# A change to a kernel

A Trainium2 kernel in Tile. Each change is traced through the code before it is run; then its result is given, and at the end why.

## The inputs

From the reference program:

~~~python
D_MODEL = 1024
BATCH = 1
SEQ = 1024
DEPTH = 1
N_MIXERS = 2
FNET_GROUPS = 8
FNET_GROUP_DIM = D_MODEL // FNET_GROUPS
DIFF_HEADS = 8
DK = D_MODEL // (2 * DIFF_HEADS)
DV = 2 * DK
QK_WIDTH = DIFF_HEADS * 2 * DK
V_WIDTH = DIFF_HEADS * DV
Q_BLOCK = 128
ALIBI_MAX_BIAS = 8.0
D_FF = 2816
CONV_WIDTH = 3
LN_EPS = 1e-5
ALPHA = (2.0 * DEPTH) ** 0.25
BETA = (8.0 * DEPTH) ** -0.25
kernel_name = "hybrid_fnet_diffattn_encoder"
_drawn_inputs = setup_inputs
def setup_inputs(seed: int = 0) -> dict:
    key = jax.random.key(seed)
    keys = iter(jax.random.split(key, 64))
    def nrm(shape, scale):
        return jax.random.normal(next(keys), shape, jnp.float32) * scale
    def gain(n):
        return 1.0 + nrm((n,), 0.02)
    d = {}
    d["x"] = nrm((BATCH, SEQ, D_MODEL), 1.0)
    d["c"] = nrm((BATCH, D_MODEL), 1.0)
    def ada(prefix):
        d[prefix + "ada_w"] = nrm((D_MODEL, 6 * D_MODEL), 0.5 * D_MODEL ** -0.5)
        d[prefix + "ada_b"] = nrm((6 * D_MODEL,), 0.01)
    def ln(name):
        d[name + "_g"] = gain(D_MODEL)
        d[name + "_b"] = nrm((D_MODEL,), 0.01)
    def ffn(prefix):
        d[prefix + "ffn_w_up"] = nrm((D_MODEL, 2 * D_FF), BETA * D_MODEL ** -0.5)
        d[prefix + "ffn_conv_w"] = nrm((CONV_WIDTH, 2 * D_FF), CONV_WIDTH ** -0.5)
        d[prefix + "ffn_conv_b"] = nrm((2 * D_FF,), 0.01)
        d[prefix + "ffn_w_down"] = nrm((D_FF, D_MODEL), BETA * D_FF ** -0.5)
    ada("l0_")
    d["l0_fnet_w_out"] = nrm((D_MODEL, D_MODEL), BETA * D_MODEL ** -0.5)
    ln("l0_ln_mix")
    ffn("l0_")
    ln("l0_ln_ffn")
    ada("l1_")
    w_qk = nrm((D_MODEL, 2 * QK_WIDTH), D_MODEL ** -0.5)
    w_v = nrm((D_MODEL, V_WIDTH), BETA * D_MODEL ** -0.5)
    d["l1_attn_w_in"] = jnp.concatenate([w_qk, w_v], axis=1)
    d["l1_attn_lambda_q1"] = nrm((DK,), 0.1)
    d["l1_attn_lambda_k1"] = nrm((DK,), 0.1)
    d["l1_attn_lambda_q2"] = nrm((DK,), 0.1)
    d["l1_attn_lambda_k2"] = nrm((DK,), 0.1)
    d["l1_attn_subln_g"] = gain(DV)
    d["l1_attn_w_out"] = nrm((V_WIDTH, D_MODEL), BETA * V_WIDTH ** -0.5)
    ln("l1_ln_mix")
    ffn("l1_")
    ln("l1_ln_ffn")
    return d
def setup_inputs(seed=0):
    import zlib
    import numpy as np
    out = dict(_drawn_inputs(seed))
    spreads = {}
    factors = {'l0_ada_b': 8.0,
     'l0_ln_mix_g': 7.338,
     'l0_ln_mix_b': 14.852,
     'l0_ffn_conv_b': 64.0,
     'l0_ln_ffn_g': 8.004,
     'l0_ln_ffn_b': 16.336,
     'l0_ffn_w_up': 3.813,
     'l0_ffn_conv_w': 3.782,
     'l0_ffn_w_down': 3.751}
    for name, (base, spread) in spreads.items():
        noise = np.random.default_rng([zlib.crc32(name.encode()), seed]).standard_normal(out[name].shape)
        drawn = base * np.exp(spread * noise) if base else spread * noise
        out[name] = __import__('jax').numpy.asarray(drawn.astype(out[name].dtype))
    for name, factor in factors.items():
        out[name] = (out[name] * factor).astype(out[name].dtype)
    return out
~~~

## The kernel

This version passes the check below. Parts that the changes do not touch are left out, as marked.

~~~python
import math
from contextlib import ExitStack, nullcontext
import concourse.bass as bass
import concourse.tile as tile
from concourse import mybir
from concourse._compat import with_exitstack
F32 = mybir.dt.float32
F32R = mybir.dt.float32r
AF = mybir.ActivationFunctionType
ALU = mybir.AluOpType
MS = bass.MemoryType
S = 1024
D = 1024
F = 2816
NB = F // 128
KT = D // 128
ALPHA = 2.0 ** 0.25
EPS = 1e-5
HALF_DC = 0.5 * S / math.sqrt(S * 128.0)
ON_POOL = frozenset((
    "ve2",
))
IN_NAMES = (
    "x", "xm", "c", "ada_w", "ada_b", "ada_b2", "ada_bc", "w_ab", "w_ny", "mix_g", "mix_b", "w_up", "cw",
    "w_down", "ffn_g", "ffn_b", "dft_seq", "dft_ch", "alt", "ny_mask", "ident",
)
@with_exitstack
def encoder_layer(ctx: ExitStack, tc: tile.TileContext, I, out: bass.AP):
    nc = tc.nc
    act, dve, pool, pe, sp = nc.scalar, nc.vector, nc.gpsimd, nc.tensor, nc.sync
    cp = ctx.enter_context(tc.tile_pool(name="cp", bufs=1))
    sm = ctx.enter_context(tc.tile_pool(name="sm", bufs=6))
    big = ctx.enter_context(tc.tile_pool(name="big", bufs=1))
    dram = ctx.enter_context(tc.tile_pool(name="dram", bufs=1, space=MS.DRAM))
    def slot(i, shape, dt, name):
        return big.tile([128] + list(shape), dt, tag=f"s{i}", name=name)
    x1d = dram.tile([S, D], F32, name="x1d")
    gd = dram.tile([NB, 128, S], F32, name="gd")
    def split(hi, lo, src, eng=None):
        act.activation(hi, src, AF.Copy)
        (eng or dve).tensor_tensor(lo, src, hi, ALU.subtract)
    def E(name):
        return pool if name in ON_POOL else dve
    mhalf = cp.tile([128, 1], F32, name="mhalf")
    pool.memset(mhalf, -0.5)
    ccol = cp.tile([128, KT], F32, name="ccol")
    sp.dma_start(ccol, I["c"])
    pairs = ((0, 4), (2, 6), (1, 5), (3, 7))
    xt = [None] * 8
    stage_c1 = []
    def c1_load(n):
        while len(stage_c1) < n:
            i = len(stage_c1)
            r = slot(36 + i, [2, 512], F32, f"c1raw{i}")
            sp.dma_start(r, I["dft_seq"][i])
            stage_c1.append(r)
    for pr in pairs:
        for t in pr[::-1]:
            xt[t] = slot(t, [D], F32, f"x{t}")
            sp.dma_start(xt[t], I["x"][128 * t : 128 * t + 128, :])
    c1_load(3)
    sel = cp.tile([128, 4, 128], F32, tag="sel", name="sel")
    pool.memset(sel, 0.0)
    for i in range(4):
        pool.memset(sel[32 * i : 32 * i + 1, i, :], 1.0)
    ca = cp.tile([128, KT], F32, name="ca")
    act.activation(ca, ccol, AF.Silu)
    cb = cp.tile([128, KT, 32], F32, name="cb")
    dve.tensor_copy(cb, ca.unsqueeze(2).broadcast_to([128, KT, 32]))
    ps = ctx.enter_context(tc.tile_pool(name="ps", bufs=1, space=MS.PSUM))
    def bank(i, name, shape=(512,)):
        return ps.tile([128] + list(shape), F32, tag=f"b{i}", name=name)
    n_x = [5]
    def xbank(name):
        n_x[0] += 1
        return bank(n_x[0] % 8, name)
    mod_r = {}
    n_aw = [0]
    AW = {1: (31, 32, 33, 34, 35, 47), 2: (31, 32, 33, 44), 0: (31, 32, 33, 44), 3: (31, 32, 33, 44),
          4: (31, 32, 33, 4, 5), 5: (31, 32, 28, 29)}
    def ada_load(sec, part=0, parts=1):
        n = 1024 // parts
        abt = cp.tile([128, 256], F32, tag="abt", bufs=2, name=f"abt{sec}_{part}")
        sp.dma_start(abt[:, : n // 4], I["ada_b"][sec] if parts == 1 else I["ada_b2"][sec, part])
        ws = []
        c0 = 1024 * sec + n * part
        for i in range(KT // parts):
            sl = AW[sec]
            w = slot(sl[(i if sec in (4, 5) else n_aw[0]) % len(sl)], [parts, n], F32, f"aw{sec}_{part}_{i}")
            n_aw[0] += 1
            rows = I["ada_w"][128 * parts * i : 128 * parts * (i + 1), c0 : c0 + n]
            sp.dma_start(w, rows.rearrange("(k p) n -> p k n", p=128))
            ws += [w[:, k, :] for k in range(parts)]
        return abt, ws, n // 4, f"{sec}_{part}"
    pms = {}
    adab = cp.tile([128, 6, 8], F32, name="adab")
    sp.dma_start(adab, I["ada_bc"].rearrange("s p k -> p s k"))
    def ada_mm(sec, loaded, col=None, bk=7, plus=0.0, c0=0, kts=range(KT)):
        abt, ws, q, nm = loaded
        if kts[0] == 0:
            pms[sec] = bank(bk, f"ada{nm}", (q,))
        pm = pms[sec]
        for kt in kts:
            for g in range(4):
                pe.matmul(pm[32 * g : 32 * g + 32, :], cb[:, kt, :], ws[kt][:, q * g : q * g + q],
                          start=(kt == 0), stop=(kt == KT - 1), tile_position=(0, 32 * g))
        if kts[-1] != KT - 1:
            return
        if col is not None:
            act.activation(abt[:, :q], pm, AF.Copy)
        else:
            dve.tensor_tensor(abt[:, :q], pm, abt[:, :q], ALU.add)
        mod_r[sec] = abt
        if col is not None:
            nb_ = q // 128
            pt = bank(7, f"adat{nm}", (nb_, 128))
            for b in range(nb_):
                pe.transpose(pt[:, b, :], abt[:, 128 * b : 128 * b + 128], ident)
            dst, src = col.rearrange("p (i b) -> p i b", b=nb_), pt.rearrange("p b (i r) -> p i b r", r=32)[:, :, :, 0]
            bias = adab[:, sec, c0 : c0 + 4 * nb_].rearrange("p (i b) -> p i b", b=nb_)
            dve.scalar_tensor_tensor(dst, src, plus, bias, ALU.add, ALU.add)
    def row_bcast(sec, dst, get_bank, scale=1.0):
        for h in range(2):
            pb = get_bank(f"bc{sec}_{h}")
            for q in range(2):
                pe.matmul(pb[:, 256 * q : 256 * q + 256], sel[:, 2 * h + q, :], mod_r[sec], start=True, stop=True)
            act.activation(dst[:, 512 * h : 512 * h + 512], pb, AF.Copy, scale=scale)
    SH1, SC1, G1, SH2, SC2, G2 = range(6)
    ident = cp.tile([128, 128], F32, name="ident")
    sp.dma_start(ident, I["ident"])
    sc1 = cp.tile([128, 8], F32, name="sc1")
    for part in range(2):
        ada_mm(SC1, ada_load(SC1, part, 2), sc1[:, 4 * part : 4 * part + 4], plus=1.0, c0=4 * part)
    sh1 = cp.tile([128, 8], F32, name="sh1")
    dch = slot(45, [512], F32, "dch")
    sp.dma_start(dch, I["dft_ch"])
    altc = cp.tile([128, 1], F32, name="altc")
    sp.dma_start(altc, I["alt"])
    nym = cp.tile([128, 8], F32, name="nym")
    sp.dma_start(nym, I["ny_mask"])
    plain = (0, 2)
    bw = {t: slot(9 + 2 * t, [512], F32, f"bw{t}") for t in plain}
    bh, bl = [], []
    for t in range(4):
        if t in plain:
            hl = slot(8 + 2 * t, [2, 512], F32R, f"bhl{t}")
            pr = ({512: hl[:, 0]}, {512: hl[:, 1]})
        else:
            pr = [slot(8 + 2 * t + i, [D], F32R, f"b{i}{t}") for i in range(2)]
            pr = [{c: v[:, c : c + 512] for c in (0, 512)} for v in pr]
        bh.append(pr[0])
        bl.append(pr[1])
    eh = [[slot(16 + 4 * t + 2 * q, [D], F32R, f"eh{q}{t}") for t in range(2)] for q in range(2)]
    el = [[slot(17 + 4 * t + 2 * q, [D], F32R, f"el{q}{t}") for t in range(2)] for q in range(2)]
    n_f = [2]
    def fold_split(name, a, b, op, h, l, cs):
        if h is None:
            E(f"f{name}_{cs.start}").tensor_tensor(l, a[:, cs], b[:, cs], op)
            return
        v = slot(39 + n_f[0] % 5, [512], F32, f"f{name}_{cs.start}")
        n_f[0] += 1
        E(f"f{name}_{cs.start}").tensor_tensor(v, a[:, cs], b[:, cs], op)
        split(h, l, v, E(f"l{name}_{cs.start}"))
    def c1_split():
        for i in range(3):
            h = slot(25 + 2 * i, [2, 512], F32R, f"c1h{i}")
            l = slot(26 + 2 * i, [2, 512], F32R, f"c1l{i}")
            split(h, l, stage_c1[i], E(f"c1l{i}"))
            c1h.append(h)
            c1l.append(l)
    c1h, c1l = [], []
    for t, t4 in pairs:
        ve = sm.tile([128, 2], F32, tag="ve2", name=f"vea{t}")
        mu = sm.tile([128, 2], F32, tag="mu2", name=f"mua{t}")
        if t in (0, 2):
            junk = slot(46, [D], F32, f"junk{t}")
            su = sm.tile([128, 2], F32, tag="su2", name=f"sua{t}")
            act.activation(junk, xt[t4], AF.Copy, accum_out=su[:, 0:1])
            dve.tensor_scalar(mu[:, 1:2], su[:, 0:1], -1.0 / D, None, ALU.mult)
            act.activation(junk, xt[t4], AF.Square, bias=mu[:, 1:2], accum_out=su[:, 1:2])
            dve.tensor_scalar(ve[:, 1:2], su[:, 1:2], 1.0 / D, EPS, ALU.mult, ALU.add)
            todo = ((0, t),)
        else:
            todo = ((1, t4), (0, t))
        for i, tt in todo:
            st = sm.tile([128, 2, 6], F32, tag="st", name=f"sta{tt}")
            for q in range(2):
                dve.bn_stats(st[:, q, :], xt[tt][:, 512 * q : 512 * q + 512])
            mv = sm.tile([128, 2], F32, tag="mv", name=f"mva{tt}")
# ... lines 190 to 192 left out
        rs = sm.tile([128, 2], F32, tag="rs2", name=f"rsa{t}")
        pool.tensor_tensor(rs, ve, mhalf.broadcast_to([128, 2]), ALU.pow)
        nb = sm.tile([128, 2], F32, tag="nb2", name=f"nba{t}")
        E(f"nb{t}").tensor_tensor(nb, mu, rs, ALU.mult)
        act.activation(xt[t4], xt[t4], AF.Identity, scale=rs[:, 1:2], bias=nb[:, 1:2])
        act.activation(xt[t], xt[t], AF.Identity, scale=rs[:, 0:1], bias=nb[:, 0:1])
    c1_split()
    dch_hl = slot(24, [2, 512], F32R, "dch_hl")
    dch_h, dch_l = dch_hl[:, 0], dch_hl[:, 1]
    nyt = slot(48, [8, 128], F32R, "nyt")
    for c0 in (0, 512):
        cs = slice(c0, c0 + 512)
        for t, t4 in pairs:
            fold_split(f"b{t}", xt[t], xt[t4], ALU.subtract, bh[t].get(c0), bl[t].get(c0, bw.get(t)), cs)
        for t, t4 in pairs:
            E(f"s{t}_{c0}").tensor_tensor(xt[t][:, cs], xt[t][:, cs], xt[t4][:, cs], ALU.add)
        for p in (0, 1):
            for q, op in ((0, ALU.add), (1, ALU.subtract)):
# ... lines 211 to 213 left out
    for r in (0, 32, 64):
        act.activation(nyt.rearrange("p a b -> p (a b)")[:, r : r + 904 : 129], altc.broadcast_to([128, 8]), AF.Copy)
    w_raw = {}
    w_slots = ((39, 43), (45, 46), (47, 35), (34, 6))
    def w_prep(gp):
        a = slot(w_slots[gp][0], [D], F32, f"wa{gp}")
        b = slot((38, 42)[gp % 2], [D], F32, f"wb{gp}")
        e = slot(w_slots[gp][1], [D], F32, f"we{gp}")
        sp.dma_start(a, I["w_ab"][0, :, gp, :])
        sp.dma_start(b, I["w_ab"][1, :, gp, :])
        pool.tensor_tensor(e, a, b, ALU.add)
        pool.tensor_tensor(a, a, b, ALU.subtract)
        w_raw[gp] = (e, a)
    g1 = slot(7, [D], F32, "g1")
    ada_mm(G1, ada_load(G1))
    for gp in range(4):
        w_prep(gp)
    P_t, Q_t = [None] * 4, [None] * 4
    zn = cp.tile([128, 128], F32R, name="zn")
    pool.memset(zn.bitcast(F32), 0.0)
    dcs = cp.tile([128, 8, 2], F32, name="dcs")
    u5 = cp.tile([128, 2, 8, 2], F32R, name="u5")
    pN = bank(6, "pN")
    n_o = [0]
    def hl3(ps_ap, hi_l, lo_l, hi_r, lo_r, first, last):
        pe.matmul(ps_ap, hi_l, hi_r, start=first, stop=False)
        pe.matmul(ps_ap, hi_l, lo_r, start=False, stop=False)
        pe.matmul(ps_ap, lo_l, hi_r, start=False, stop=last)
    def obank(name):
        n_o[0] += 1
        return bank(n_o[0] % 4, name)
    def mm_odd(c):
        c0 = c // 4 * 512
        cs = slice(128 * c - c0, 128 * c - c0 + 128)
        po = obank(f"po{c}")
        for i, t in enumerate((0, 2, 1, 3)):
            if c0 not in bh[t]:
                pe.matmul(po, bw[t][:, cs], stage_c1[t // 2][:, t % 2, :], start=(i == 0), stop=(i == 3))
                continue
            hl3(po, bh[t][c0][:, cs], bl[t][c0][:, cs], c1h[t // 2][:, t % 2, :], c1l[t // 2][:, t % 2, :], i == 0, i == 3)
        return po
    def mm_even(c):
        cs = slice(128 * c, 128 * c + 128)
        pv = obank(f"pe{c}")
        for q in range(2):
            fs = slice(256 * q, 256 * q + 256)
            for t in range(2):
                hl3(pv[:, fs], eh[q][t][:, cs], el[q][t][:, cs], c1h[2][:, t, fs], c1l[2][:, t, fs], t == 0, t == 1)
        return pv
    def odd(u):
        return u.rearrange("p (h i r) -> p h i r", h=2, r=2)[:, :, :, 1]
    def even(u):
        return u.rearrange("p (h i r) -> p r h i", h=2, r=4)[:, 0:4:2]
    uv = {}
    LOOK = 2
    pos_ = {c: mm_odd(c) for c in range(LOOK)}
    for c in range(8):
# ... lines 271 to 275 left out
        pv_v = pv.rearrange("p (q h i) -> p q h i", q=2, h=2)
        sc = sc1[:, c : c + 1]
        act.activation(odd(uh), po_v, AF.Identity, scale=sc)
        dve.scalar_tensor_tensor(odd(ul), po_v, sc, odd(uh), ALU.mult, ALU.subtract)
# ... lines 280 to 284 left out
            pos_[c + LOOK] = mm_odd(c + LOOK)
        for k, u in enumerate((uh, ul)):
            pe.matmul(pN, nyt[:, c, :], u[:, 0:512], start=(c == 0 and k == 0), stop=(c == 7 and k == 1))
        if c % 2 == 0:
            continue
        gp = c // 2
        pp = bank(4, f"pp{gp}")
        pq = bank(5, f"pq{gp}")
        for dst, base, rng in ((pp, 0, slice(0, 512)), (pq, 256, slice(512, 1024))):
            for e in range(2):
                uh, ul = uv[2 * gp + e]
                ls = slice(base + 128 * e, base + 128 * e + 128)
                hl3(dst, dch_h[:, ls], dch_l[:, ls], uh[:, rng], ul[:, rng], e == 0, e == 1)
        P_t[gp] = slot(36 + gp, [2, 512], F32R, f"P{gp}")
        Q_t[gp] = slot(40 + gp, [2, 512], F32R, f"Q{gp}")
        split(P_t[gp][:, 0, :], P_t[gp][:, 1, :], pp)
        pool.memset(Q_t[gp][:, :, 0:1].bitcast(F32), 0.0)
        split(Q_t[gp][:, 0, 1:512], Q_t[gp][:, 1, 1:512], pq[:, 1:512])
        if c == 1:
            row_bcast(G1, g1, lambda n: bank(4 + int(n[-1]), n), 1.0 / ALPHA)
            for gp in range(4):
                for w in w_raw[gp]:
                    dve.tensor_tensor(w, w, g1, ALU.mult)
        if c == 1:
            ada_mm(SH1, ada_load(SH1), sh1)
            shpm = cp.tile([128, 8, 2], F32, name="shpm")
            for k, sgn in ((0, 1.0), (1, -1.0)):
                dve.tensor_scalar(shpm[:, :, k], sh1, sgn * HALF_DC, None, ALU.mult)
        if c == 3:
            sh2 = cp.tile([128, 8], F32, name="sh2")
            ada_mm(SH2, ada_load(SH2), sh2)
        if c == 5:
            sc2 = cp.tile([128, 8], F32, name="sc2")
            ada_mm(SC2, ada_load(SC2), sc2, plus=1.0)
    alt = cp.tile([128, 128], F32R, name="alt")
    act.activation(alt, altc.broadcast_to([128, 128]), AF.Copy)
    W = {}
    for gp in range(4):
        for k, w in enumerate(w_raw[gp]):
            h = slot(8 + 4 * gp + 2 * k, [D], F32R, f"wh{gp}_{k}")
            l = slot(9 + 4 * gp + 2 * k, [D], F32R, f"wl{gp}_{k}")
            with tc.issue_after(last_u.ins) if gp >= 2 else nullcontext():
                split(h, l, w)
            W[gp, k] = (h, l)
    zt = slot(34, [2, 4, 128], F32R, "zt")
    pool.memset(zt.bitcast(F32), 0.0)
    wr = slot(6, [D], F32, "wnr")
    pool.memset(wr, 0.0)
    for r in (0, 32, 64):
        sp.dma_start(wr[r : r + 8, :], I["w_ny"])
    dve.tensor_tensor(wr, wr, g1, ALU.mult)
    wn = slot(45, [D], F32R, "wn")
    act.activation(wn, wr, AF.Copy)
    dve.tensor_tensor(wn[32:40], wr[32:40], wn[32:40], ALU.subtract)
    dve.tensor_tensor(dcs, dcs, shpm, ALU.add)
    split(u5[:, 0], u5[:, 1], dcs)
    p5 = bank(4, "p5", (4, 2))
    for e in range(2):
        ls = slice(128 * e, 128 * e + 128)
        hl3(p5, dch_h[:, ls], dch_l[:, ls], u5[:, 0, e::2, :], u5[:, 1, e::2, :], e == 0, e == 1)
    split(zt[:, 0, :, 0], zt[:, 1, :, 0], p5[:, :, 1])
    for gp in range(4):
        split(P_t[gp][:, 0, 0:1], P_t[gp][:, 1, 0:1], p5[:, gp, 0:1])
    p8 = bank(5, "p8", (8, 2))
    for k in range(2):
        pe.matmul(p8, alt, u5[:, k], start=(k == 0), stop=(k == 1))
    nyk = slot(44, [512], F32R, "nyk")
    act.activation(nyk[:, 1:512], pN[:, 1:512], AF.Copy)
    dve.tensor_tensor(nyk[64:72, 1:512], pN[64:72, 1:512], nyk[64:72, 1:512], ALU.subtract)
    for k, dst in ((0, nyk[:, 0:1]), (1, zn[:, 0:1])):
        n5 = cp.tile([128, 1], F32, name=f"n5_{k}")
        n5j = cp.tile([128, 8], F32, name=f"n5j_{k}")
        dve.scalar_tensor_tensor(n5j, p8[:, :, k], 1.0, nym, ALU.mult, ALU.mult, accum_out=n5)
        act.activation(dst, n5, AF.Copy)
        dve.tensor_tensor(dst[64:72], n5[64:72], dst[64:72], ALU.subtract)
    mixg = slot(47, [D], F32, "mixg")
    sp.dma_start(mixg, I["mix_g"])
    mixb = slot(46, [D], F32, "mixb")
    sp.dma_start(mixb, I["mix_b"])
    h2t = [slot(k, [S], F32, f"h2t{k}") for k in range(KT)]
    def inv_std(ss, name, eps=EPS):
        ve = sm.tile([128, 1], F32, tag="ve", name=f"ve_{name}")
        dve.tensor_scalar(ve, ss, 1.0 / D, eps, ALU.mult, ALU.add)
        rs = sm.tile([128, 1], F32, tag="rs", name=f"rs_{name}")
        pool.tensor_tensor(rs, ve, mhalf, ALU.pow)
        return rs
    TILES = (1, 2, 0, 3)
    mix, hs_ = {}, {}
    def mix_mm(n_t, h, between=None):
        t = TILES[n_t]
        ts_ = slice(128 * t, 128 * t + 128)
        if h == 0:
            xr = []
            for m, src in ((0, I["x"]), (1, I["xm"])):
                v = slot(25 + (2 * n_t + m) % 3, [D], F32, f"xr{t}_{m}")
                sp.dma_start(v, src[ts_, :])
                xr.append(v)
            s_ = [slot((30, 33, 28, 29)[(2 * n_t + m) % 4], [D], F32, f"s{t}_{m}") for m in range(2)]
            mix[n_t] = xr, s_, [sm.tile([128, 2], F32, tag=f"sum{m}", name=f"sum{t}_{m}") for m in range(2)], {}
        hs = slice(512 * h, 512 * h + 512)
        pa = bank((4 * n_t + 2 * h) % 6, f"A{t}_{h}")
        pb = bank((4 * n_t + 2 * h + 1) % 6, f"B{t}_{h}")
        mix[n_t][3][h] = pa, pb
        def a_mm(gp):
            hl3(pa, P_t[gp][:, 0, ts_], P_t[gp][:, 1, ts_], W[gp, 0][0][:, hs], W[gp, 0][1][:, hs], gp == 0, False)
        def b_mm(gp):
            hl3(pb, Q_t[gp][:, 0, ts_], Q_t[gp][:, 1, ts_], W[gp, 1][0][:, hs], W[gp, 1][1][:, hs],
                gp == 0, gp == 3 and t > 0)
        if (n_t, h) == (3, 1):
            for gp in range(4):
                a_mm(gp)
                b_mm(gp)
            pe.matmul(pa, nyk[:, ts_], wn[:, hs], start=False, stop=True)
            return
        for gp in range(4):
            a_mm(gp)
        if between:
            between()
        for gp in range(4):
            b_mm(gp)
        pe.matmul(pa, nyk[:, ts_], wn[:, hs], start=False, stop=True)
        if t == 0:
            for gp in range(4):
                hl3(pb, zt[:, 0, gp, :], zt[:, 1, gp, :], W[gp, 0][0][:, hs], W[gp, 0][1][:, hs], False, False)
            pe.matmul(pb, zn, wn[:, hs], start=False, stop=True)
    def mix_ev(n_t, h):
        xr, s_, sums, banks = mix[n_t]
        pa, pb = banks[h]
        hs = slice(512 * h, 512 * h + 512)
        for m in range(2):
            dve.tensor_tensor(xr[m][:, hs], xr[m][:, hs], pa, ALU.add)
        for m in range(2):
            dve.scalar_tensor_tensor(s_[m][:, hs], pb, (-1.0, 1.0)[m], xr[m][:, hs], ALU.mult, ALU.add,
                                     accum_out=sums[m][:, h : h + 1])
    def mix_norm(n_t):
        t = TILES[n_t]
        xr, s_, sums, _ = mix[n_t]
        for m in range(2):
            nm = f"m{t}_{m}"
            x1 = s_[m]
            nmu = sm.tile([128, 1], F32, tag="nmu", name=f"nmu{nm}")
            dve.tensor_scalar(nmu, sums[m][:, 0:1], sums[m][:, 1:2], -1.0 / D, ALU.add, ALU.mult)
            ss = sm.tile([128, 1], F32, tag="ss", name=f"ss{nm}")
            act.activation(xr[m], x1, AF.Square, bias=nmu, accum_out=ss)
            rs = inv_std(ss, nm, EPS / ALPHA**2)
            sx = sm.tile([128, 1], F32, tag="sx", name=f"sx{nm}")
            dve.scalar_tensor_tensor(x1, x1, nmu, mixg, ALU.add, ALU.mult)
            dve.scalar_tensor_tensor(x1, x1, rs, mixb, ALU.mult, ALU.add, accum_out=sx)
            sp.dma_start(x1d[512 * m + 128 * t : 512 * m + 128 * t + 128, :], x1)
            nmu2 = sm.tile([128, 1], F32, tag="nmu2", name=f"nmv{nm}")
            dve.tensor_scalar(nmu2, sx, -1.0 / D, None, ALU.mult)
            hh = slot((35, (48, 48, 34, 34)[n_t])[m], [D], F32, f"h{nm}")
            ss2 = sm.tile([128, 1], F32, tag="ss2", name=f"st{nm}")
            act.activation(hh, x1, AF.Square, bias=nmu2, accum_out=ss2)
            rs2 = inv_std(ss2, "h" + nm)
            nb = sm.tile([128, 1], F32, tag="nb", name=f"nb{nm}")
            pool.tensor_tensor(nb, nmu2, rs2, ALU.mult)
            if n_t < 3 or m:
                pool.tensor_scalar(hh, x1, rs2, nb, ALU.mult, ALU.add)
            else:
                act.activation(hh, x1, AF.Identity, scale=rs2, bias=nb)
            hs_[n_t, m] = hh
    def mix_tr(n_t, m, qs=(0, 1)):
        t = TILES[n_t]
        ts_ = slice(128 * t, 128 * t + 128)
        hh, nm = hs_[n_t, m], f"m{t}_{m}"
        for q in qs:
            pt = bank(6 + q, f"tr{nm}_{q}", (4, 128))
            for b in range(4):
                k = 4 * q + b
                pe.transpose(pt[:, b, :], hh[:, 128 * k : 128 * k + 128], ident)
            for b in range(4):
                k = 4 * q + b
                if m == 0:
                    parts = [(h2t[k][:, ts_], pt[:, b, :])]
                elif t == 0:
                    parts = [(h2t[k][:, 512:513], pt[:, b, 0:1]), (h2t[k][:, 897:1024][:, ::-1], pt[:, b, 1:128])]
                else:
                    parts = [(h2t[k][:, 897 - 128 * t : 1025 - 128 * t][:, ::-1], pt[:, b, :])]
                for dst, src in parts:
                    if n_t < 2 or (n_t == 2 and m == 0) or b % 2:
                        act.activation(dst, src, AF.Identity, scale=sc2[:, k : k + 1], bias=sh2[:, k : k + 1])
                    else:
                        dve.tensor_scalar(dst, src, sc2[:, k : k + 1], sh2[:, k : k + 1], ALU.mult, ALU.add)
    raws = {}
    def up_load(j):
        sl = {0: (24, 27), 1: (40, 41), 3: (47, 30)}.get(j, (27, 30) if j % 2 else (28, 29))
        raws[j] = []
        for q in range(2):
            r = slot(sl[q], [4, 256], F32, f"wu{j}_{q}")
            sp.dma_start(r, I["w_up"][j, q])
            raws[j].append(r)
    def plain_w(j, slots, vs=(0, 1)):
        res = {}
        for kh in range(2):
            for v in vs:
                o = slot(slots[2 * kh + v], [2, 4, 128], F32R, f"a{j}_{kh}{v}")
                src = raws[j][kh][:, :, 128 * v : 128 * v + 128]
                act.activation(o[:, 0], src, AF.Copy)
                E(f"a{j}").tensor_tensor(o[:, 1], src, o[:, 0], ALU.subtract)
                for q in range(4):
                    res[4 * kh + q, v] = (o[:, 0, q, :], o[:, 1, q, :])
        return res
    def ends(a):
        return a.rearrange("p (a b) -> p a b", b=128)[:, 0::7]
    GRP = (lambda a: a[:, 128:384], lambda a: a[:, 641:897], ends, lambda a: a[:, 384:642])
    front = ExitStack()
    front.enter_context(tc.manual_schedule(engines={mybir.EngineType.PE}))
    l_g2 = ada_load(G2)
    for n_t in range(4):
        if n_t < 2:
            mix_mm(n_t, 0, lambda: ada_mm(G2, l_g2, kts=range(4 * n_t, 4 * n_t + 4)))
        else:
            mix_mm(n_t, 0, lambda: mix_tr(n_t - 2, 0))
        mix_ev(n_t, 0)
        if n_t == 3:
            break
        mix_mm(n_t, 1, (lambda: mix_tr(0, 1)) if n_t == 2 else None)
        mix_ev(n_t, 1)
        mix_norm(n_t)
        if n_t == 2:
            up_load(0)
    a0 = plain_w(0, (31, 45, 32, 44), (0,))
    mix_mm(3, 1)
    T_slots = list(range(8, 24)) + list(range(36, 44)) + [35, 44, 25, 26]
    B = {(kh, ph): [h2t[4 * kh + q][:, 512 * ph : 512 * ph + 512] for q in range(4)] for kh in range(2) for ph in range(2)}
    Hh = [slot(T_slots[2 * k], [S], F32R, f"Hh{k}") for k in range(KT)]
    Hl = [slot(T_slots[2 * k + 1], [S], F32R, f"Hl{k}") for k in range(KT)]
    ops = {}
    def h_split(gi):
        parts = (slice(0, 128), slice(897, 1024)) if gi == 2 else ((128, 384), (641, 897), None, (384, 642))[gi]
        for g in parts if gi == 2 else (slice(*parts),):
            for k in range(KT):
                split(Hh[k][:, g], Hl[k][:, g], h2t[k][:, g], dve)
    mix_tr(1, 1)
    h_split(0)
    a0.update(plain_w(0, (31, 45, 32, 44), (1,)))
    mix_ev(3, 1)
    up_load(1)
    mix_norm(3)
    def quarter(kh, ph):
        r = slice(512 * ph, 512 * ph + 512)
        return [Hh[4 * kh + q][:, r] for q in range(4)], [Hl[4 * kh + q][:, r] for q in range(4)]
    for kh in range(2):
        ops[f"B{kh + 1}1"], ops[f"B{kh + 1}2"] = quarter(kh, 0), quarter(kh, 1)
    def t_op(name, n, pieces):
        hi, lo = [], []
        for i in range(2):
            h = slot(T_slots[16 + 4 * n + 2 * i], [2, 512], F32R, f"T{name}h{i}")
            l = slot(T_slots[17 + 4 * n + 2 * i], [2, 512], F32R, f"T{name}l{i}")
            for q in range(2):
                split(h[:, q, :], l[:, q, :], pieces[2 * i + q])
                hi.append(h[:, q, :])
                lo.append(l[:, q, :])
        ops[name] = (hi, lo)
    def comb(name, x, y, op, sl):
        out_ = []
        for i in range(2):
            v = slot(sl + i, [2, 512], F32, f"{name}_{i}") if sl is not None else None
            for q in range(2):
                o = x[2 * i + q] if v is None else v[:, q, :]
                E(name).tensor_tensor(o, x[2 * i + q], y[2 * i + q], op)
                out_.append(o)
        return out_
    cw = cp.tile([128, NB, 2, 4], F32, name="cw")
    sp.dma_start(cw, I["cw"])
    def plain_mm(acc, w, v, g):
        for k in range(KT):
            hl3(acc, *w[k, v], g(Hh[k]), g(Hl[k]), k == 0, k == KT - 1)
    def gated(j, u_v, u_g):
        tv = []
        for v, u in ((0, u_v), (1, u_g)):
            tt = slot(3 + (2 * j + v) % 3, [S], F32, f"t{j}_{v}")
            w = cw[:, j, v, :]
            act.activation(tt, u, AF.Identity, scale=w[:, 1:2], bias=w[:, 3:4])
            dve.scalar_tensor_tensor(tt[:, 1:S], u[:, 0 : S - 1], w[:, 0:1], tt[:, 1:S], ALU.mult, ALU.add)
            dve.scalar_tensor_tensor(tt[:, 0 : S - 1], u[:, 1:S], w[:, 2:3], tt[:, 0 : S - 1], ALU.mult, ALU.add)
            tv.append(tt)
        act.activation(tv[1], tv[1], AF.Gelu)
        gg = u_g
# ... lines 565 to 571 left out
    def first_mm(j, gi):
        g = GRP[gi]
        for v in range(2):
            dst = g(uf[j][v])
            acc = bank((4, 5, 0, 1, 2, 3)[n_f1[0] % 6], f"x{j}_{gi}{v}", tuple(dst.shape[1:]))
            n_f1[0] += 1
            plain_mm(acc, first_w[j], v, g)
            act.activation(dst, acc, AF.Copy)
    first_mm(0, 0)
    h_split(1)
    mix_tr(2, 0)
    first_w[1] = plain_w(1, (36, 37, 38, 39))
    first_mm(0, 1)
    first_mm(1, 0)
    mix_tr(2, 1)
    h_split(2)
    first_mm(1, 1)
    mix_tr(3, 0)
    first_mm(0, 2)
    mix_tr(3, 1)
    front.enter_context(tc.manual_schedule(engines={mybir.EngineType.DVE, mybir.EngineType.Activation}))
    h_split(3)
    first_mm(1, 2)
    ops["T3"] = ops["B12"]
    def t3_split(qs):
        for q in qs:
            split(ops["T3"][0][q], ops["T3"][1][q], T3[q])
    between = {
        0: lambda: t_op("T1", 0, T1),
        1: lambda: t3_split(range(4)),
        2: lambda: t_op("T4", 2, T4),
        4: lambda: gated(0, *uf[0]),
    }
    A_slots = [33, 45, 48, 34, 24, 47, 46]
    A_first = {2: [45, 30, 44, 45, 30, 34, 46], 3: [34, 45, 48, 34, 45, 27, 46], 4: [34, 45, 48, 47, 46, 34, 45]}
    for j in range(2, NB):
# ... lines 608 to 620 left out
        def a_split(upto):
            while len(o_of) < min(upto, 7):
                n = len(o_of)
                o = slot(A_first.get(j, A_slots)[n], [2, 4, 128], F32R, f"a{j}_{n}")
                split(o[:, 0], o[:, 1], a_of[n])
                o_of.append(o)
        def product(n, tname):
            a_split(n + 1)
            acc = xbank(f"x{j}_{n}")
            th, tl = ops[tname]
            for kt in range(4):
                hl3(acc, o_of[n][:, 0, kt, :], o_of[n][:, 1, kt, :], th[kt], tl[kt], kt == 0, kt == 3)
            if j == 2:
                between.get(n, lambda: None)()
                a_split(n + 4)
            return acc
# ... lines 637 to 645 left out
        if j == NB - 1:
            g2 = slot(29, [D], F32, "g2")
            row_bcast(G2, g2, xbank)
        p12 = slot(6, [2, 512], F32, f"p12_{j}")
        u34 = slot(7, [2, 512], F32, f"u34_{j}")
# ... lines 651 to 653 left out
        x = product(0, "B11")
        act.activation(p1, x, AF.Copy)
        x = product(1, "T2")
        dve.tensor_tensor(u2, x, p1, ALU.add)
# ... lines 658 to 673 left out
    NK = NB // 2
    PAIRS = [(k, min(2, NK - k)) for k in range(0, NK, 2)]
    NP = len(PAIRS)
# ... lines 677 to 681 left out
    def w_load(kh, nh, i, slots=None):
        k, n = PAIRS[i]
        w = slot((slots or bq[kh, nh])[i], [n, 512], F32, f"wd{kh}{nh}_{k}{'r' if slots else ''}")
        r0 = 128 * (NK * kh + k)
        sp.dma_start(w, I["w_down"][r0 : r0 + 128 * n, 512 * nh : 512 * nh + 512].rearrange("(k p) n -> p k n", p=128))
        Bq[kh, nh, i] = w
    def g_load(mh, kh, i, dst=None):
        k, n = PAIRS[i]
        n_g[0] += dst is None
        g = dst if dst is not None else slot((33, 34, 47, 48)[n_g[0] % 4 - 1], [n, 512], F32, f"gr{n_g[0]}")
        k0 = NK * kh + k
        sp.dma_start(g, gd[k0 : k0 + n, :, 512 * mh : 512 * mh + 512].rearrange("k p c -> p k c"))
        return g
    def sub(eng, d, x, y):
        eng.tensor_tensor(d, x, y, ALU.subtract)
        return d
    def block(i, of, name):
        return slot(bq[of][i], [PAIRS[i][1], 512], F32, f"{name}{i}")
    W_OF = {1: (0, 0), 2: (1, 0), 5: (0, 1), 6: (1, 1)}
    def load_w(p, i):
        if p in W_OF:
            w_load(*W_OF[p], i)
    def load_g(p, i):
        if p == 1:
            raw_g[p, i] = g_load(0, 0, i)
        elif p == 2:
            raw_g[p, i] = g_load(0, 1, i, block(i, (1, 1), "gA12_"))
        elif p == 5:
            Sg[i] = g_load(1, 0, i, block(i, (1, 0), "Sg"))
            raw_g[p, i] = g_load(1, 1, i)
        elif p == 7:
            raw_g[p, i] = g_load(0, 0, i)
        elif p == 4:
            raw_g[p, i] = g_load(1, 1, i, block(i, (1, 0), "gA22_"))
    ADDED = {6: (0, 0), 3: (0, 1), 7: (1, 0)}
    def add_block(p, i):
        if p not in ADDED:
            return
        mh, kh = ADDED[p]
        k, n = PAIRS[i]
        k0 = NK * kh + k
        pool.dma_start(raw_g[p, i] if p == 7 else Sg[i],
                       gd[k0 : k0 + n, :, 512 * mh : 512 * mh + 512].rearrange("k p c -> p k c"), accum_op=ALU.add)
    def comb_w(p, i):
        B = {(kh, nh): Bq.get((kh, nh, i)) for kh in range(2) for nh in range(2)}
# ... lines 727 to 737 left out
    def add_w(p, i):
        if p == 7:
            pool.dma_start(Bq[0, 0, i], Bq[0, 1, i], accum_op=ALU.add)
        elif p == 4:
            k, n = PAIRS[i]
            r0 = 128 * (NK + k)
            pool.dma_start(Bq[0, 1, i], I["w_down"][r0 : r0 + 128 * n, 0:512].rearrange("(k p) n -> p k n", p=128),
                           accum_op=ALU.add)
    def comb_g(p, i):
        r = raw_g.pop((p, i), None)
        if p == 5:
            dve.tensor_tensor(Sg[i], Sg[i], r, ALU.add)
        return Sg[i] if p in (5, 6, 3) else r
    fin = bq[0, 0] + bq[1, 1]
    n_op = [0]
    def operands(p, i, ab):
        res = []
        single = PAIRS[i][1] == 1 and p not in (7, 4)
        k = n_op[0] % 2
        n_op[0] += PAIRS[i][1] == 2 and not (p == 4 and i < 3)
        for side in range(2):
            hs, ls = (((28, 31), (32, 24)), ((45, 46), (27, 30)))[side]
# ... lines 760 to 763 left out
            if single:
                hl = slot((25, 26)[side], [2, 512], F32R, f"d{p}_{side}s{i}")
                h, l = hl[:, 0:1], hl[:, 1:2]
            else:
                h = slot(h_s, [PAIRS[i][1], 512], F32R, f"d{p}_{side}h{i}")
                l = slot(l_s, [PAIRS[i][1], 512], F32R, f"d{p}_{side}l{i}")
# ... lines 770 to 772 left out
    L, R = slice(0, 512), slice(512, 1024)
    C = [[slot(c, [D], F32, f"C{hf}_{m}") for m, c in enumerate(sl)] for hf, sl in enumerate(((0, 1, 4, 5), (2, 6, 7, 3)))]
    xr = {}
    def xu_load(m, h):
        v = slot((35, 44)[m % 2], [512], F32, f"xu{m}_{h}")
        sp.dma_start(v, x1d[128 * m : 128 * m + 128, 512 * h : 512 * h + 512])
        xr[0, m, h] = v
    def x_load(half, m):
        xr[half, m] = slot((35, 44, 47, 48)[m], [D], F32, f"xf{half}_{m}")
        r0 = 512 * half + 128 * m
        sp.dma_start(xr[half, m], x1d[r0 : r0 + 128, :])
    def store(half, m):
        r0 = 512 * half + 128 * m
        (pool, sp)[half].dma_start(out[r0 : r0 + 128, :], C[half][m])
    def evac(p, m, x):
        c0, c1 = C[0][m], C[1][m]
        nm = f"f{p}{m}"
        if p == 1:
            act.activation(c1[:, L], x, AF.Copy, scale=-1.0)
        elif p == 2:
            dve.tensor_tensor(c0[:, L], c1[:, L], x, ALU.subtract)
        elif p == 5:
            act.activation(c1[:, R], x, AF.Copy)
        elif p == 6:
            dve.tensor_tensor(c1[:, L], c1[:, L], x, ALU.subtract)
            dve.tensor_tensor(c1[:, R], c1[:, R], c1[:, L], ALU.add)
        elif p == 3:
            dve.tensor_tensor(c0[:, R], c1[:, R], x, ALU.subtract)
        elif p == 7:
            dve.tensor_tensor(c1[:, R], c1[:, R], x, ALU.add)
            dve.tensor_tensor(c1[:, L], c1[:, L], x, ALU.add)
        else:
# ... lines 805 to 807 left out
            rs = sm.tile([128, 1], F32, tag="rs", name=f"rs{nm}")
            if m in sq_rows:
                dve.tensor_tensor(t, x[0], g2[:, L], ALU.mult)
                dve.scalar_tensor_tensor(c1[:, L], t, 1.0, c1[:, L], ALU.mult, ALU.add, accum_out=st[:, 0:1])
                nmu = sm.tile([128, 1], F32, tag="nmu", name=f"nmu{nm}")
                dve.tensor_scalar(nmu, st[:, 0:1], st[:, 1:2], -1.0 / D, ALU.add, ALU.mult)
                ss = sm.tile([128, 1], F32, tag="ss", name=f"ss{nm}")
                junk = cp.tile([128, D], mybir.dt.bfloat16, tag="sel", name=f"junk{nm}")
                act.activation(junk, c1, AF.Square, bias=nmu, accum_out=ss)
                ve = sm.tile([128, 1], F32, tag="ve", name=f"ve{nm}")
                dve.tensor_scalar(ve, ss, 1.0 / D, EPS, ALU.mult, ALU.add)
                pool.tensor_tensor(rs, ve, mhalf, ALU.pow)
            else:
# ... lines 821 to 824 left out
                mv = sm.tile([128, 2], F32, tag="mv", name=f"mv{nm}")
                dve.bn_aggr(mv, st)
                ve = sm.tile([128, 1], F32, tag="ve", name=f"ve{nm}")
                dve.tensor_scalar(ve, mv[:, 1:2], EPS, None, ALU.add)
                pool.tensor_tensor(rs, ve, mhalf, ALU.pow)
                nmu = sm.tile([128, 1], F32, tag="nmu", name=f"nmu{nm}")
# ... lines 831 to 833 left out
            if nd < D:
                nb = sm.tile([128, 1], F32, tag="nb", name=f"nb{nm}")
                E(f"nbt{m}").tensor_tensor(nb, nmu, rs, ALU.mult)
                act.activation(c1[:, hi], c1[:, hi], AF.Identity, scale=rs, bias=nb)
                E(f"ng{m}").tensor_tensor(c1[:, hi], c1[:, hi], ffg[:, hi], ALU.mult)
                E(f"nf{m}").tensor_tensor(c1[:, hi], c1[:, hi], ffb[:, hi], ALU.add)
# ... lines 840 to 844 left out
    def x_parts(m):
        return 2 if m in (3,) else 1
    sums = [cp.tile([128, 2], F32, name=f"sumu{m}") for m in range(4)]
    def upper_half(m, h):
        c0, hs = C[0][m][:, 512 * h : 512 * h + 512], slice(512 * h, 512 * h + 512)
        E(f"uh{h}").tensor_tensor(c0, c0, g2[:, hs], ALU.mult)
        dve.scalar_tensor_tensor(c0, xr[0, m, h], ALPHA, c0, ALU.mult, ALU.add, accum_out=sums[m][:, h : h + 1])
    def upper(m):
        nmu = sm.tile([128, 1], F32, tag="nmu", name=f"nmufu{m}")
        dve.tensor_scalar(nmu, sums[m][:, 0:1], sums[m][:, 1:2], -1.0 / D, ALU.add, ALU.mult)
        normed(0, m, nmu)
    def normed(half, m, nmu):
        c, nm = C[half][m], f"fn{half}{m}"
        ss = sm.tile([128, 1], F32, tag="ss", name=f"ss{nm}")
        junk = cp.tile([128, D], mybir.dt.bfloat16, tag="sel", name=f"junk{nm}")
        act.activation(junk, c, AF.Square, bias=nmu, accum_out=ss)
        rs = inv_std(ss, nm)
        nb = sm.tile([128, 1], F32, tag="nb", name=f"nb{nm}")
        E(f"unb{m}").tensor_tensor(nb, nmu, rs, ALU.mult)
        act.activation(c, c, AF.Identity, scale=rs, bias=nb)
        E(f"ug{m}").tensor_tensor(c, c, ffg, ALU.mult)
        E(f"ub{m}").tensor_tensor(c, c, ffb, ALU.add)
        store(half, m)
    st1 = []
    def lower(m):
# ... lines 870 to 874 left out
        if m in sq_rows:
            st = sm.tile([128, 2], F32, tag=f"stl{m}", bufs=1, name=f"stl{m}")
# ... lines 877 to 880 left out
        st = sm.tile([128, D // n, 6], F32, tag=f"stl{m}", bufs=1, name=f"stl{m}")
# ... lines 882 to 886 left out
    ready, early, opnd, loaded, added, added_w, prepared, split_n = {}, {}, {}, 0, 0, 0, 0, 0
    TAIL = {3: 2, 7: 2, 4: 4}
    acc, late = None, []
    XL = {(7, 5): (1, 0), (4, 0): (1, 1), (4, 1): (1, 2), (4, 2): (1, 3)}
    UL = {**{(6, i): (i - 1, 0) for i in range(1, 5)}, **{((7, i) if i else (3, 5)): (i, 1) for i in range(4)}}
# ... lines 892 to 960 left out
    def cs(k, f):
        return f(2.0 * np.pi * ((n * k[None, :]) % S) / S) * scale
    k1 = np.arange(1, 512, 2)
    odd = np.concatenate([cs(k1, np.cos), cs(k1, np.sin)], 1)
    k0 = np.arange(0, 512, 4)
    c0 = cs(k0, np.cos)
# ... lines 967 to 972 left out
    k2 = np.arange(2, 512, 4)
# ... lines 974 to 995 left out
def _order():
    return list(range(513)) + list(range(1023, 512, -1))
def arrange(i):
    import numpy as np
    def rows(v):
        return np.ascontiguousarray(np.broadcast_to(v, (128, v.shape[0])))
    x = i["x"][0]
# ... lines 1003 to 1029 left out
def kernel(**inputs):
# ... lines 1031 to 1036 left out
    aps = {
        k: nc.dram_tensor(f"in_{k}_dram", a.shape, mybir.dt.from_np(a.dtype), kind="ExternalInput").ap()
        for k, a in arrays.items()
    }
    out = nc.dram_tensor("out_0_dram", (S, D), F32, kind="ExternalOutput").ap()
# ... lines 1042 to 1046 left out
~~~

## The check

Each version is built for the chip and then run in the instruction-level simulator with its race detector on. The run must end, and the outputs must be finite and agree with the reference within bounds. A version can fail by a data race, a semaphore race, a deadlock, NaN or inf, wrong values, a read of memory that it has not written, or a refusal by the build. The simulator fills memory that was never written with NaN and refuses most reads of bytes that still belong to an earlier tile. Tile gives a tile its slot at its first write; tiles of one tag take their slots in the order in which the code first writes them, while other ready work may be reordered; a deadlock over slots is found when the kernel is built.

## Change 1, to the kernel above

~~~diff
--- before.py
+++ after.py
@@ -77,7 +77,7 @@
     mod_r = {}
     n_aw = [0]
     AW = {1: (31, 32, 33, 34, 35, 47), 2: (31, 32, 33, 44), 0: (31, 32, 33, 44), 3: (31, 32, 33, 44),
-          4: (31, 32, 33, 4, 5), 5: (31, 32, 28, 29)}
+          4: (31, 32, 33, 4, 5), 5: (31, 32, 24)}
     def ada_load(sec, part=0, parts=1):
         n = 1024 // parts
         abt = cp.tile([128, 256], F32, tag="abt", bufs=2, name=f"abt{sec}_{part}")
@@ -95,7 +95,7 @@
     pms = {}
     adab = cp.tile([128, 6, 8], F32, name="adab")
     sp.dma_start(adab, I["ada_bc"].rearrange("s p k -> p s k"))
-    def ada_mm(sec, loaded, col=None, bk=7, plus=0.0, c0=0, kts=range(KT)):
+    def ada_mm(sec, loaded, bk=7, kts=range(KT)):
         abt, ws, q, nm = loaded
         if kts[0] == 0:
             pms[sec] = bank(bk, f"ada{nm}", (q,))
@@ -104,21 +104,24 @@
             for g in range(4):
                 pe.matmul(pm[32 * g : 32 * g + 32, :], cb[:, kt, :], ws[kt][:, q * g : q * g + q],
                           start=(kt == 0), stop=(kt == KT - 1), tile_position=(0, 32 * g))
-        if kts[-1] != KT - 1:
-            return
-        if col is not None:
-            act.activation(abt[:, :q], pm, AF.Copy)
-        else:
-            dve.tensor_tensor(abt[:, :q], pm, abt[:, :q], ALU.add)
-        mod_r[sec] = abt
-        if col is not None:
-            nb_ = q // 128
-            pt = bank(7, f"adat{nm}", (nb_, 128))
-            for b in range(nb_):
-                pe.transpose(pt[:, b, :], abt[:, 128 * b : 128 * b + 128], ident)
-            dst, src = col.rearrange("p (i b) -> p i b", b=nb_), pt.rearrange("p b (i r) -> p i b r", r=32)[:, :, :, 0]
-            bias = adab[:, sec, c0 : c0 + 4 * nb_].rearrange("p (i b) -> p i b", b=nb_)
-            dve.scalar_tensor_tensor(dst, src, plus, bias, ALU.add, ALU.add)
+        if kts[-1] == KT - 1:
+            if sec in (G1, G2):
+                dve.tensor_tensor(abt[:, :q], pm, abt[:, :q], ALU.add)
+            else:
+                act.activation(abt[:, :q], pm, AF.Copy)
+            mod_r[sec] = abt
+    def ada_fin(sec, loaded, col, plus=0.0, c0=0):
+        abt, ws, q, nm = loaded
+        nb_ = q // 128
+        pt = bank(7, f"adat{nm}", (nb_, 128))
+        for b in range(nb_):
+            pe.transpose(pt[:, b, :], abt[:, 128 * b : 128 * b + 128], ident)
+        dst, src = col.rearrange("p (i b) -> p i b", b=nb_), pt.rearrange("p b (i r) -> p i b r", r=32)[:, :, :, 0]
+        bias = adab[:, sec, c0 : c0 + 4 * nb_].rearrange("p (i b) -> p i b", b=nb_)
+        dve.scalar_tensor_tensor(dst, src, plus, bias, ALU.add, ALU.add)
+    def ada_col(sec, loaded, *col, **kw):
+        ada_mm(sec, loaded)
+        ada_fin(sec, loaded, *col, **kw)
     def row_bcast(sec, dst, get_bank, scale=1.0):
         for h in range(2):
             pb = get_bank(f"bc{sec}_{h}")
@@ -130,7 +133,7 @@
     sp.dma_start(ident, I["ident"])
     sc1 = cp.tile([128, 8], F32, name="sc1")
     for part in range(2):
-        ada_mm(SC1, ada_load(SC1, part, 2), sc1[:, 4 * part : 4 * part + 4], plus=1.0, c0=4 * part)
+        ada_col(SC1, ada_load(SC1, part, 2), sc1[:, 4 * part : 4 * part + 4], plus=1.0, c0=4 * part)
     sh1 = cp.tile([128, 8], F32, name="sh1")
     dch = slot(45, [512], F32, "dch")
     sp.dma_start(dch, I["dft_ch"])
@@ -306,16 +309,16 @@
                 for w in w_raw[gp]:
                     dve.tensor_tensor(w, w, g1, ALU.mult)
         if c == 1:
-            ada_mm(SH1, ada_load(SH1), sh1)
+            ada_col(SH1, ada_load(SH1), sh1)
             shpm = cp.tile([128, 8, 2], F32, name="shpm")
             for k, sgn in ((0, 1.0), (1, -1.0)):
                 dve.tensor_scalar(shpm[:, :, k], sh1, sgn * HALF_DC, None, ALU.mult)
         if c == 3:
             sh2 = cp.tile([128, 8], F32, name="sh2")
-            ada_mm(SH2, ada_load(SH2), sh2)
+            ada_col(SH2, ada_load(SH2), sh2)
         if c == 5:
             sc2 = cp.tile([128, 8], F32, name="sc2")
-            ada_mm(SC2, ada_load(SC2), sc2, plus=1.0)
+            l_sc2 = ada_load(SC2)
     alt = cp.tile([128, 128], F32R, name="alt")
     act.activation(alt, altc.broadcast_to([128, 128]), AF.Copy)
     W = {}
@@ -491,15 +494,22 @@
     front = ExitStack()
     front.enter_context(tc.manual_schedule(engines={mybir.EngineType.PE}))
     l_g2 = ada_load(G2)
+    fill = {
+        (0, 0): lambda: ada_mm(SC2, l_sc2, kts=range(0, 4)),
+        (0, 1): lambda: ada_mm(SC2, l_sc2, kts=range(4, 8)),
+        (1, 0): lambda: (ada_fin(SC2, l_sc2, sc2, plus=1.0), ada_mm(G2, l_g2, kts=range(0, 3))),
+        (1, 1): lambda: ada_mm(G2, l_g2, kts=range(3, 6)),
+        (2, 1): lambda: (ada_mm(G2, l_g2, kts=range(6, 8)), mix_tr(0, 1)),
+    }
     for n_t in range(4):
         if n_t < 2:
-            mix_mm(n_t, 0, lambda: ada_mm(G2, l_g2, kts=range(4 * n_t, 4 * n_t + 4)))
+            mix_mm(n_t, 0, fill[n_t, 0])
         else:
             mix_mm(n_t, 0, lambda: mix_tr(n_t - 2, 0))
         mix_ev(n_t, 0)
         if n_t == 3:
             break
-        mix_mm(n_t, 1, (lambda: mix_tr(0, 1)) if n_t == 2 else None)
+        mix_mm(n_t, 1, fill[n_t, 1])
         mix_ev(n_t, 1)
         mix_norm(n_t)
         if n_t == 2:
~~~

### Trace

1. The hunks in order.
 - `AW[5]` goes from `(31, 32, 28, 29)` to `(31, 32, 24)`: slots of the eight G2 weight tiles, tags s31, s32, s24.
 - `ada_mm` loses `col`, `plus` and `c0`. Its last part adds the bias for G1 and G2 and copies otherwise. PSUM bank is still `bk=7`.
 - `ada_fin` is new: transposes into bank 7, then `scalar_tensor_tensor` into `col`. `ada_col` calls both.
 - SC1, SH1 and SH2 call `ada_col`.
 - At `c == 5` only `l_sc2 = ada_load(SC2)` remains. The SC2 matmuls move into the mix.
 - `fill` spreads SC2 and G2 over `mix_mm` calls (0,0), (0,1), (1,0), (1,1), (2,1), under `manual_schedule` of the PE. It touches bank 7, the abt tag, slots 31, 32, 33, 4, 5, 24, and `sc2`.

2. Is the split of `ada_mm` the same work for SC1, SH1 and SH2? Before, `col is not None` chose the copy, and the calls with no col were `ada_mm(G1, ...)` and G2. Now `if sec in (G1, G2)` makes the same choice. The names G1 and G2 are bound by `SH1, SC1, G1, SH2, SC2, G2 = range(6)` before the first call. `ada_fin` computes `nb_ = q // 128`: q = 128 for the SC1 halves, giving nb_ = 1 and 4 columns; q = 256 for the others, giving 2 and 8. `ada_col(SC1, ..., plus=1.0, c0=4 * part)` passes the keywords on. Values are unchanged here.

3. SC2 tiles. For sec 4 the index is i mod 5 in `(31, 32, 33, 4, 5)`: i = 0 to 4 take 31, 32, 33, 4, 5, and i = 5, 6, 7 take 31, 32, 33 again. Tile 5 waits for kt 0, tile 6 for kt 1, tile 7 for kt 2. All three of those kts run in `fill[0, 0]` (`range(0, 4)`), and kts 4 to 7 run in `fill[0, 1]`. No needed tile waits on a later matmul.

4. Who else takes those slots while SC2 now lives longer? Slot 33 is also `s_` with m = 1 of n_t = 0, from `(30, 33, 28, 29)[1]`. It is first written by `mix_ev(0, 0)` on the Vector engine, which must then wait until kt 7 at (0,1). Does the PE need that evacuation before (0,1)? `mix_mm(0, 0)` uses banks 0 and 1; `mix_mm(0, 1)` uses `(4 * n_t + 2 * h) % 6` = 2 and 3. It does not, so the PE reaches kt 7 and slot 33 frees: a delay only. Slots 4 and 5 become `h2t[4]` and `h2t[5]`, first written by `mix_tr(0, 0)` at (2,0), after kts 3 and 4.

5. G2 tiles. i mod 3 in `(31, 32, 24)`: i = 0 to 7 take 31, 32, 24, 31, 32, 24, 31, 32. Tile 0 waits for SC2 tile 5, done at (0,1), and is read at (1,0). Tiles 3, 4, 5 follow kts 0, 1, 2 at (1,0) and are read at (1,1). Tiles 6 and 7 follow kts 3 and 4 and are read at (2,1). Slot 24 held `dch_hl`, whose last printed use is `p5`, before the mix. Its next tile is `up_load(0)` with `(24, 27)`, called after `mix_norm(2)`, by when kts 2 and 5 are past. The weight slots close without a cycle.

6. abt tag, `bufs=2`: the order is SC1 twice, G1, SH1, SH2, SC2, G2. SC2 and G2 are live together and are exactly two; SH1 and SH2 ended with their transposes. This fits.

7. Is `sc2` written before it is read? `ada_fin(SC2, l_sc2, sc2, plus=1.0)` stands in `fill[1, 0]`. The printed readers are the evacuations in `mix_tr`, first called at (2,0). The Vector instruction that writes it precedes them in the code, so Tile orders the read after it.

8. Bank 7, walked through in code order; `bank` draws from a pool with `bufs=1`, one tag per bank. At (0,0) `pms[SC2] = bank(7, ...)`; it stays open over (0,1), where kt 7 stops it and ScalarE copies it out. At (1,0) `ada_fin` takes bank 7 for `pt`, written after that copy. Then `ada_mm(G2, l_g2, kts=range(0, 3))` runs `kts[0] == 0`, so `pms[G2]` takes bank 7 after the `scalar_tensor_tensor` that reads `pt`. Both waits point backward. Does anything between (0,0) and (0,1) want bank 7? The mix banks are modulo 6, so 0 to 5, and no `mix_tr` runs before (2,0). SC2 closes.

9. Now G2, which is open in bank 7 from (1,0). (1,1) does kts 3, 4, 5. The group ends only in `fill[2, 1]`, with `ada_mm(G2, l_g2, kts=range(6, 8))` and the `tensor_tensor` reading `pm`. What lies between? At (2,0) the call is `mix_mm(n_t, 0, lambda: mix_tr(n_t - 2, 0))`, that is `mix_tr(0, 0)`. The second argument is `m`, not a choice of halves; `qs` keeps its default `(0, 1)`. The loop is `for q in qs: pt = bank(6 + q, ...)`. For q = 0 this takes bank 6, free since `pN` was evacuated. For q = 1 it takes bank 7.

10. Can that tile get bank 7 at that point? The first write of the q = 1 tile is a `pe.transpose` at (2,0). The slot is held by `pms[G2]` until all of its accessors have run, including the matmuls of kts 6 and 7 and the Vector add after them. Those matmuls come later in PE code order, at (2,1), and `front.enter_context(tc.manual_schedule(engines={mybir.EngineType.PE}))` makes the PE's order the written one. So the transpose waits for the G2 bank, and the G2 matmuls that would free it sit behind the transpose on the same queue. In the code before the change, `range(4 * n_t, 4 * n_t + 4)` finished G2 at (1,0), ahead of every `mix_tr`.

11. Could another engine break the cycle? The bank's release needs kts 6 and 7 themselves, and only the PE runs those. A second buffer is excluded by `bufs=1`, and the h2t evacuations do not touch the G2 tile. The cycle needs no timing coincidence.

12. Remaining places. `mix_tr(0, 1)` in `fill[2, 1]` follows the end of G2 and would take banks 6 and 7 after the add. `fill[n_t, 1]` is looked up for n_t = 0, 1, 2 only, because n_t = 3 breaks before it; all three keys exist. `fill[n_t, 0]` is used for n_t = 0 and 1, and both exist.

13. Weighing: weight slots, abt buffers, `sc2` order and values all close. One fault stands, certain on every schedule that keeps the PE in written order: bank 7 is held by the unfinished G2 group across `mix_tr(0, 0)`, whose second half needs the same bank. The forecast is a deadlock over slots, found while the kernel is built. The residual doubt is only whether the builder's manual schedule holds the PE strictly to code order.

Verdict before the run: it deadlocks (chance of passing: 4 in 100).

### Result

The version deadlocked.

~~~text
DeadlockException: Deadlock detected!
Tile wu1_0_1741 (needed by I-1742, InstDMACopy from kernel.py::478) is waiting for a slot of tag 's40' of pool 'big' (bufs=1); all of that tag's slots are held by Q0_582.
Tile wu1_1_1743 (needed by I-1744, InstDMACopy from kernel.py::478) is waiting for a slot of tag 's41' of pool 'big' (bufs=1); all of that tag's slots are held by Q1_748.
Tile xr3_1_1593 (needed by I-1594, InstDMACopy from kernel.py::383) is waiting for a slot of tag 's26' of pool 'big' (bufs=1); all of that tag's slots are held by xr0_0_1398.
Tile trm1_0_1_1429 (needed by I-1430, InstMatmult from kernel.py::458) is waiting for a slot of tag 'b7' of pool 'ps' (bufs=1); all of that tag's slots are held by ada5_0_1277.
Tile wu0_1_1589 (needed by I-1590, InstDMACopy from kernel.py::478) is waiting for a slot of tag 's27' of pool 'big' (bufs=1); all of that tag's slots are held by xr0_1_1400.
Tile a0_00_1648 (needed by I-1649, InstActivation from kernel.py::486) is waiting for a slot of tag 's31' of pool 'big' (bufs=1); all of that tag's slots are held by aw5_0_6_1095.
Tile a0_01_1731 (needed by I-1732, InstActivation from kernel.py::486) is waiting for a slot of tag 's45' of pool 'big' (bufs=1); all of that tag's slots are held by wn_1028.
Tile hm2_0_1364 (needed by I-1366, InstActivation from kernel.py::441) is waiting for a slot of tag 's35' of pool 'big' (bufs=1); all of that tag's slots are held by hm1_0_1217.
If the tiles on a line above must be live at the same time, raise bufs= for their tag or give some of them another tag.
  line 1052, in kernel: with _tile.TileContext(nc, schedule_with_timeline_sim=True) as tc:
~~~

## Trying a fix

Step 10 of the trace found this fault: `trm1_0_1_1429` is the q = 1 tile of `mix_tr(0, 0)`, tag `b7`, and `ada5_0_1277` is `pms[G2]`. The slot is held while kts 6 and 7 sit at (2,1). All eight kts must run by (1,1).

~~~diff
--- before.py
+++ after.py
@@ -499,6 +499,6 @@
         (0, 1): lambda: ada_mm(SC2, l_sc2, kts=range(4, 8)),
         (1, 0): lambda: (ada_fin(SC2, l_sc2, sc2, plus=1.0), ada_mm(G2, l_g2, kts=range(0, 3))),
-        (1, 1): lambda: ada_mm(G2, l_g2, kts=range(3, 6)),
-        (2, 1): lambda: (ada_mm(G2, l_g2, kts=range(6, 8)), mix_tr(0, 1)),
+        (1, 1): lambda: ada_mm(G2, l_g2, kts=range(3, 8)),
+        (2, 1): lambda: mix_tr(0, 1),
     }
     for n_t in range(4):
~~~

The G2 group now stops at (1,1), so its Vector add frees bank 7 without any PE work behind `mix_tr(0, 0)`. New within one call: weight tiles 6 and 7 wait for kts 3 and 4 of that same call, which precede kts 6 and 7, so no cycle forms. No tile is added. A second fault in the moved SC2 work or in slot 24, whose uses are partly left out, remains possible but looks small. Chance of passing: 90 in 100.

The patched version passed the check.

The run confirms that ending G2 at (1,1) removes the deadlock and that no second fault hid behind it; the patched version was not run on a chip. "All eight kts must run by (1,1)" is too strong: kts 6 and 7 could also run at (2,0) ahead of `mix_tr(0, 0)`. The patch cures the fault but gives up the G2 share at (2,1), which now falls to (1,1).

## Why change 1 failed

The rule comes from the code and the build's message: with one buffer per tag and a fixed PE order, a tile's last PE work has to stand before the PE's first write of the next tile of that tag. In the passing kernel, `range(4 * n_t, 4 * n_t + 4)` ended G2 at (1,0), and no `mix_tr` is called before (2,0).

On a chip. The build stops while the instructions are being ordered, so no program exists and nothing reaches a chip.

The trace in hindsight. Steps 9 and 10 decided it, and they hold. Step 13's doubt whether the manual schedule keeps the PE to code order is settled by the build: the scheduler did not run kts 6 and 7 ahead of the transpose. The patched version passes with the same weight slots, abt buffers and `sc2` order, which agrees with steps 3 to 7 in finding no cycle there.

To carry over. When an accumulation is spread over later places in a fixed PE order, list every PSUM tile of the same tag first written between its first and last matmul, default arguments such as `qs=(0, 1)` included; with one buffer per tag, any such tile written on the PE closes a cycle.
